# A change to a kernel

A Trainium2 kernel in raw Bass for eight cores. Each change is traced through the code before it is run; then its result is given, and at the end why.

## The inputs

From the reference program:

~~~python
D_MODEL = 1024
BATCH = 8
SEQ = 4096
DEPTH = 2
DEC_BATCH = 4
DEC_SEQ = 4096
PAST_LEN = 128
CHUNK = 128
A_HEADS = 4
A_HEAD_DIM = 128
A_WIDTH = A_HEADS * A_HEAD_DIM
B_WINDOWS = (2, 4, 8, 16)
B_GROUPS = len(B_WINDOWS)
B_GROUP_DIM = 128
B_WIDTH = B_GROUPS * B_GROUP_DIM
AB_IN = 2 * A_WIDTH + B_WIDTH
AB_OUT = A_WIDTH + B_WIDTH
C_WIDTH = D_MODEL
CONV_W = 3
D_FF = -(-8 * D_MODEL // (3 * 256)) * 256
N_AB_LAYERS = (DEPTH + 1) // 2
N_C_LAYERS = DEPTH // 2
EPS = 1e-6
kernel_name = "hybrid_gmlp_pool_shortconv_encoder"
def setup_inputs(seed: int = 0) -> dict:
    key = jax.random.key(seed)
    ks = jax.random.split(key, 17)
    f32 = jnp.float32
    nrm = lambda k, shape, scale: jax.random.normal(k, shape, f32) * scale
    return {
        "x_prompt": jax.random.normal(ks[0], (BATCH, SEQ, D_MODEL), f32),
        "x_sample": jax.random.normal(ks[1], (DEC_BATCH, DEC_SEQ, D_MODEL), f32),
        "norm_g": 1.0 + nrm(ks[2], (DEPTH, 4, D_MODEL), 0.02),
        "ab_w_in": nrm(ks[3], (N_AB_LAYERS, D_MODEL, AB_IN), D_MODEL ** -0.5),
        "ab_v_norm_g": 1.0 + nrm(ks[4], (N_AB_LAYERS, A_WIDTH), 0.02),
        "ab_w_spatial": nrm(ks[5], (N_AB_LAYERS, A_HEADS, CHUNK, CHUNK), CHUNK ** -0.5),
        "ab_b_spatial": 1.0 + nrm(ks[6], (N_AB_LAYERS, A_HEADS, CHUNK), 0.02),
        "ab_w_pool": nrm(ks[7], (N_AB_LAYERS, B_GROUPS, B_GROUP_DIM, B_GROUP_DIM), B_GROUP_DIM ** -0.5),
        "ab_pool_scale": 1.0 + nrm(ks[8], (N_AB_LAYERS, B_WIDTH), 0.02),
        "ab_w_out": nrm(ks[9], (N_AB_LAYERS, AB_OUT, D_MODEL), AB_OUT ** -0.5),
        "c_w_in": nrm(ks[10], (N_C_LAYERS, D_MODEL, 3 * C_WIDTH), D_MODEL ** -0.5),
        "c_conv_w": nrm(ks[11], (N_C_LAYERS, CONV_W, C_WIDTH), CONV_W ** -0.5),
        "c_w_out": nrm(ks[12], (N_C_LAYERS, C_WIDTH, D_MODEL), C_WIDTH ** -0.5),
        "ffn_w_gate": nrm(ks[13], (DEPTH, D_MODEL, D_FF), D_MODEL ** -0.5),
        "ffn_w_up": nrm(ks[14], (DEPTH, D_MODEL, D_FF), D_MODEL ** -0.5),
        "ffn_w_down": nrm(ks[15], (DEPTH, D_FF, D_MODEL), D_FF ** -0.5),
    }
~~~

## The kernel

This version passes the check below. Parts that the changes do not touch are left out, as marked.

~~~python
# ... lines 1 to 4 stand in the diff
from concourse.bass_utils import run_bass_kernel_spmd
F32 = mybir.dt.float32
BF16 = mybir.dt.bfloat16
AF = mybir.ActivationFunctionType
ALU = mybir.AluOpType
D = 1024
SEQ = 4096
DFF = 2816
NFF = 22
EPS = 1e-6
N_CORES = 8
FULL_TILES = [512] * 8
PART_TILES = [384, 512, 384, 384, 384]
TILE_T = FULL_TILES + PART_TILES
NT = len(TILE_T)
HALO_TILE = 8
# ... lines 21 to 24 left out
ZC0, UC0, VC0, O0, FF0, DN0, CC0, O1, FF1, DN1 = 0, 2, 4, 6, 10, 32, 40, 48, 52, 74
# ... lines 26 to 31 left out
CAST_A = 52
NDIRECT = 32
# ... lines 34 to 38 left out
def build_wsrc(inp):
# ... lines 40 to 51 left out
    def ffn(layer):
        wg, wu, wd = inp["ffn_w_gate"][layer], inp["ffn_w_up"][layer], inp["ffn_w_down"][layer]
        for f in range(NFF):
            g = _pack_k(wg, ar(128 * f, 128 * f + 128)).reshape(128, 8, 128)
            u = _pack_k(wu, ar(128 * f, 128 * f + 128)).reshape(128, 8, 128)
            parts.append(np.concatenate([g, u], axis=2).reshape(128, 2048))
        for i in range(8):
            parts.append(_pack_k(wd, ar(128 * i, 128 * i + 128)))
# ... lines 60 to 91 left out
NWSP = 1028
# ... lines 93 to 100 left out
def core_plan(core):
# ... lines 102 to 106 left out
    tiles = []
# ... lines 108 to 116 left out
        self.sem, self.step, self.count, self.value = None, step, 0, {}
    def tick(self, *key):
        self.count += self.step
        self.value[key] = self.count
        return self.step
    def at(self, *key):
        return self.value.get(key, 1)
# ... lines 124 to 126 left out
    def then_inc(self, sem, by):
        return self
    def wait_ge(self, sem, value):
        return self
# ... lines 131 to 134 left out
def advance(steps, k):
    for _ in range(k):
        if next(steps, "end") == "end":
            return
def finish_steps(steps):
    for _ in steps:
        pass
SIG_NAMES = ("group", "evac", "rstd", "square", "vn", "tap0", "fold", "xg", "sqsum", "scaled", "resid", "pooled",
             "stats", "shift", "mixed", "gated", "ffh", "cvprod", "conv1", "conv2", "convd", "edge", "cast", "setup",
             "pedge", "ends", "pconst", "ppart", "pleft", "halocol")
# ... lines 145 to 147 left out
LAST = NT - 1
MIX_AT, OUT_AT = 5, 7
N1_SLOT = [8, 8, 9, 9, 10, 10, 11, 11, 13, 13, 13, 14, 14, 15, 15, 16, 16, 18]
# ... lines 151 to 156 stand in the diff
        if n < NT:
# ... lines 158 to 168 stand in the diff
            uses += [(DN0 + i, ("o", 1, n, i)) for i in range(8)]
        if 0 <= n - 1 < NT:
            uses += [(CC0 + k, ("c", n - 1, k, 0)) for k in range(8)]
        if 0 <= n - 2 < NT:
            uses += [(O1 + s, ("o", 2, n - 2, 2 * s + 1)) for s in range(4)]
    for n in range(NT):
        uses += [(FF1 + f, ("p", 1, n, f)) for f in range(NFF)]
# ... lines 176 to 179 left out
def build_nc():
# ... lines 181 to 185 left out
    wsp_d = nc.dram_tensor("wsp", [128, NWSP], F32, kind="ExternalInput").ap()
    ice_d = nc.dram_tensor("ice", [128, NT * 64], F32, kind="ExternalInput").ap()
    wbf = nc.dram_tensor("wbf", [SLAB_OFF[-1]], BF16).ap()
    width = lambda t: TILE_T[t] + int(t == HALO_TILE)
# ... lines 190 to 194 left out
    def sb(name, shape, dt):
        return es.enter_context(nc.sbuf_tensor(name, shape, dt))
    with es:
        XW = 544
        XA = [sb(f"XA{s}", [128, 8, XW], F32) for s in range(2)]
        X2 = sb("X2", [128, 8, 512], F32)
        X = [XA[0], XA[1], X2]
        XG = [sb(f"XG{s}", [128, 8, XW], BF16) for s in range(3)]
# ... lines 203 to 209 left out
        RING = sb("RG", [128, 46 * 256], BF16)
# ... lines 211 to 232 left out
        PS = es.enter_context(nc.psum_tensor("PS", [128, 8, 512], F32))
# ... lines 234 to 240 left out
        cst_in, wsp_in = dma_sem("cst_in"), dma_sem("wsp_in")
# ... lines 242 to 262 left out
        WP = WSPB[:, 512:1024].rearrange("p (g d) -> p g d", g=4)
        WSH = WSPB[:, 1024:1028]
# ... lines 265 to 271 stand in the diff
        G = lambda idx, c: CST[:, C_G + idx * 8 + c: C_G + idx * 8 + c + 1]
        CW = lambda k, c: CST[:, C_CW + k * 8 + c: C_CW + k * 8 + c + 1]
# ... lines 274 to 276 left out
        nchunk = lambda t: TILE_T[t] // 128 + int(t == HALO_TILE)
        zparts = lambda t: [(0, TILE_T[t] + (32 if t == HALO_TILE else 16))] if TILE_T[t] < 500 else [(0, 264), (264, 528)]
        zlast = lambda t: len(zparts(t)) - 1
        oute = lambda k, t: width(t) if k < 2 else TILE_T[t]
        USES = ring_plan()
        flat_x = lambda x, n: x[:, :, :].rearrange("p a b -> p (a b)").bitcast(BF16)[:, 0:256 * n]
        AREA = {"RG": (RING[:, :], 46), "X2": (flat_x(X2, 32), 32), "XA0": (flat_x(XA[0], 34), 34),
                "CB": (CBB[:, :, :].rearrange("p a b -> p (a b)"), 32),
# ... lines 285 to 291 stand in the diff
        place, before, first, lies_in = [], [], [], []
        area, pos, owner, seen = "RG", 0, {}, set()
        for k, (j, key) in enumerate(USES):
            n = SLAB_COLS[j] // 256
            allowed = areas(j, key[2] if key[0] in "opg" else key[1])
            if area not in allowed:
                area, pos = "RG", 0
# ... lines 299 to 307 left out
            first.append(j < NDIRECT and j not in seen)
            seen.add(j)
            pos += n
        last_in = {a: max(k for k in range(len(USES)) if lies_in[k] == a) for a in AREA}
# ... lines 312 to 317 stand in the diff
        rot = 0
        for k in n_first:
            cols = SLAB_COLS[USES[k][0]]
# ... lines 321 to 332 left out
        bank_of = {}
# ... lines 334 to 344 left out
        def tensor_program(pe):
# ... lines 346 to 363 left out
            def sums(sq, q, n, bankno, freed, key):
# ... lines 365 to 367 left out
                pe.matmul(PS[:, bankno, 0:n], ONES[:, :], sq[:, 4 * q, 0:n], start=q == 0, stop=q == 1).then_inc(
                    group.sem, group.tick("s", *key, q))
            post_freed, pre_freed = [None], [None]
            def n1_sum(t, h, q):
                sums(SQ, q, tile_width(t) // 2, POST, post_freed[0], ("n1", t, h))
                if q == 1:
                    post_freed[0] = ("n1", t, h)
# ... lines 375 to 378 left out
            def post_sum(k, t, q):
                sums(SQ, q, oute(k, t), POST, post_freed[0], ("post", k, t))
                if q == 1:
                    post_freed[0] = ("post", k, t)
            def pre_sum(k, t, q):
                sums(SQP, q, oute(k, t), PRE, pre_freed[0], ("pre", k, t))
                if q == 1:
                    pre_freed[0] = ("pre", k, t)
            def zvu(n):
                xg = XG[0]
# ... lines 389 to 395 left out
                                pe.wait_ge(xg_ready.sem, xg_ready.at("n1", n, kc))
# ... lines 397 to 429 left out
            def cin(c, chunks):
                xg = XG[0]
# ... lines 432 to 459 left out
            def out_group(k, t, i, s3, col, nk, rhs):
                b = bank(("o", k, t, i), evac, "id", k, t, i)
                Te = oute(k, t)
                for kc in range(nk):
                    if i == 0:
# ... lines 465 to 471 left out
                        elif k == 2:
                            if kc == 0:
                                pe.wait_ge(ends.sem, ends.at("last", t))
                            pe.wait_ge(convd.sem, convd.at(t, kc))
# ... lines 476 to 480 left out
                        else:
                            pe.wait_ge(ffh.sem, ffh.at(1, t, kc))
                    ins = pe.matmul(PS[:, b, 0:Te], s3[:, kc, col:col + 128], rhs(kc), start=kc == 0, stop=kc == nk - 1)
                ins.then_inc(group.sem, group.tick("o", k, t, i))
            def out(k, t):
                Te = oute(k, t)
                for i in range(8):
# ... lines 488 to 495 left out
                    else:
                        s3 = slab_ready((DN0 if k == 1 else DN1) + i, t).rearrange("p (k c) -> p k c", k=NFF)
                        out_group(k, t, i, s3, 0, NFF, lambda kc: Hc[kc][:, 0:Te])
# ... lines 499 to 508 stand in the diff
                        for kc in range(8):
                            if l == 1 and f == 0 and u == 0 and kc % 4 == 0:
                                pe.wait_ge(g3_in[t % 2][kc // 4], 16 * (t // 2 + 1))
                            if l == 0 and f == 0 and u == 0:
                                pe.wait_ge(xg_ready.sem, xg_ready.at("pre", 0, t, kc))
# ... lines 514 to 520 stand in the diff
                    if i == 1:
                        post_sum(*key, 1)
                    if i == 17:
# ... lines 524 to 530 stand in the diff
            def fold_pool():
                for s in range(4):
                    k = use_of[O0 + s, 0]
                    s3 = place[k].rearrange("p (k c) -> p k c", k=8)
                    pe.wait_ge(cast.sem, cast.at(k, 1))
                    if s == 0:
                        pe.wait_ge(setup.sem, setup.at("wsp", 1))
                        pe.wait_ge(rstd.sem, rstd.at("wp", 3))
                    for gg in range(2):
                        b = bank(("f", s, gg), fold, k, gg)
                        for i in range(2):
                            ins = pe.matmul(PS[:, b, 256 * i:256 * i + 256], WP[:, 2 * gg + i, :], s3[:, 2 * gg + i, :],
# ... lines 543 to 563 stand in the diff
                            post_sum(0, n, 1)
                        if f in PRE_SUMS:
                            pre_sum(0, n, PRE_SUMS.index(f))
                    if n + 1 < NT:
                        n1_sums(n + 1, f)
            for n in range(NT):
                for i, _ in enumerate(out(1, n)):
# ... lines 571 to 594 left out
        def scalar_program(act):
# ... lines 596 to 607 left out
            def n1(t):
                HW = tile_width(t) // 2
                for h in range(2):
                    sl = slice(h * HW, h * HW + HW)
                    for c in range(8):
                        if h == 0:
                            act.wait_ge(x_in[t % 2][c], 16 * (t // 2 + 1))
                        s = sq_slot(SQ, c, ("n1", t, h))
                        act.activation(out=s[:, 0:HW], in_=XA[t % 2][:, c, sl], func=AF.Square, scale=1.0, bias=0.0).then_inc(
                            square.sem, square.tick("n1", t, h, c))
                        yield
                    act.wait_ge(group.sem, group.at("s", "n1", t, h, 1))
                    if t > 0:
                        act.wait_ge(xg_ready.sem, xg_ready.at("n1", t - 1, 7))
                    root(RS1[:, sl], PS[:, POST, 0:HW], HW, ("n1", t, h))
                    yield
            def zvu(n):
# ... lines 625 to 674 left out
            def cin(c, chunks):
                T, Te = TILE_T[c], width(c)
                for k in chunks:
# ... lines 678 to 689 left out
                    if k >= 2:
                        act.wait_ge(convd.sem, convd.at(c, k - 2))
                        act.wait_ge(ends.sem, ends.at("ec", c, k - 2))
                    elif c > 0:
                        act.wait_ge(ends.sem, ends.at("ec", c - 1, 7))
                        act.wait_ge(convd.sem, convd.at(c - 1, 7))
                    elif k == 0:
                        act.wait_ge(ffh.sem, ffh.at(0, LAST, NFF - 1))
                    act.activation(out=GB[r][:, 0:T], in_=PS[:, bank_of.get(("c", c, k, 0), 2), 0:T], func=AF.Copy).then_inc(
# ... lines 699 to 704 left out
            def out(k, t):
                Te = oute(k, t)
                for i in range(8):
# ... lines 708 to 710 left out
                    act.activation(out=s[:, 0:Te], in_=PS[:, b, 0:Te], func=AF.Square, scale=1.0, bias=0.0).then_inc(
# ... lines 712 to 723 left out
            def post_root(k, t):
                Te = oute(k, t)
                act.wait_ge(group.sem, group.at("s", "post", k, t, 1))
                if r1_last[0] is not None:
                    act.wait_ge(scaled.sem, scaled.at(*r1_last[0], 7))
                r1_last[0] = (k, t)
                root(R1[:, 0:Te], PS[:, POST, 0:Te], Te, ("post", k, t))
            def pre_squares(k, t):
                Te = oute(k, t)
                for c in range(8):
                    act.wait_ge(resid.sem, resid.at(k, t, c))
                    s = sq_slot(SQP, c, ("pre", k, t))
                    act.activation(out=s[:, 0:Te], in_=x_now(k, t, c), func=AF.Square, scale=1.0, bias=0.0).then_inc(
                        square.sem, square.tick("pre", k, t, c))
                    yield
            def pre_root(k, t):
                Te = oute(k, t)
                act.wait_ge(group.sem, group.at("s", "pre", k, t, 1))
                if r2_last[0] is not None:
                    act.wait_ge(xg_ready.sem, xg_ready.at("pre", *r2_last[0], 7))
                r2_last[0] = (k, t)
# ... lines 745 to 765 stand in the diff
                    s3 = place[k].rearrange("p (k c) -> p k c", k=8)
                    for gg in range(2):
                        act.wait_ge(group.sem, group.at("f", s, gg))
                        act.activation(out=s3[:, 2 * gg:2 * gg + 2, :],
                                       in_=PS[:, bank_of.get(("f", s, gg), 2), :].rearrange("p (k c) -> p k c", k=2),
                                       func=AF.Copy).then_inc(fold.sem, fold.tick(k, gg))
            finish_steps(n1(0))
            act.wait_ge(cst_in, 16)
            act.wait_ge(wsp_in, 16)
            for g in range(4):
                act.activation(out=WSPB[:, 512 + 128 * g:640 + 128 * g], in_=WSPF[:, 512 + 128 * g:640 + 128 * g],
                               func=AF.Identity, scale=CST[:, C_PSC + g:C_PSC + g + 1], bias=0.0).then_inc(
# ... lines 778 to 798 stand in the diff
                        post_root(0, n)
                    advance(steps, N1_SLOT.count(f))
                    if n < NT and CHAIN_AT + 2 <= f < CHAIN_AT + 10:
                        advance(squares, 1)
                    if n < NT and f == PRE_ROOT:
                        pre_root(0, n)
            def conv_and_out(n):
                key = (1, n) if n < NT else (2, LAST - 2)
                ci = cin(n - 1, range(8))
                squares = pre_squares(*key)
                for k in range(8):
                    advance(ci, 1)
                    if k == 0:
                        post_root(*key)
                    advance(ci, 2)
                    if k > 0:
                        advance(squares, 1)
# ... lines 816 to 822 stand in the diff
                o = out(1, n)
                if behind_down(n):
                    post_root(*behind_down(n))
                    squares = pre_squares(*behind_down(n))
                    for some in (2, 3, 3):
                        advance(squares, some)
# ... lines 829 to 836 left out
            squares = pre_squares(2, LAST - 1)
# ... lines 838 to 843 left out
            for n in range(NT):
                fs = ffn(1, n)
# ... lines 846 to 848 left out
                else:
                    post_root(2, LAST)
                    squares = pre_squares(2, LAST)
# ... lines 852 to 860 left out
        def vector_program(dve):
# ... lines 862 to 873 left out
            def xn_out(t):
                W = tile_width(t)
                for c in range(8):
                    if c == 0:
                        dve.wait_ge(cst_in, 16)
                        dve.wait_ge(rstd.sem, rstd.at("n1", t, 1))
                        if t > 0:
                            dve.wait_ge(group.sem, group.at("vlast", t - 1))
                    dve.scalar_tensor_tensor(out=XG[0][:, c, 0:W], in0=XA[t % 2][:, c, 0:W], scalar=G(0, c),
                                             in1=RS1[:, 0:W], op0=ALU.mult, op1=ALU.mult).then_inc(
                                                 xg_ready.sem, xg_ready.tick("n1", t, c))
                    yield
            def n1_quads(t):
                for h in range(2):
                    for _ in quads(SQ, ("n1", t, h), tile_width(t) // 2):
                        yield
# ... lines 890 to 945 left out
            def mix(n):
                T = TILE_T[n]
                nj = T // 128
                for h in range(4):
# ... lines 950 to 969 left out
                    dve.tensor_tensor(out=AB[h][:, 0:Te], in0=fb[:, 0:Te], in1=H[:, h, 0:Te], op=ALU.mult).then_inc(
                        gated.sem, gated.tick(n, h))
                    yield
            def scale(k, t, c):
# ... lines 974 to 977 left out
                dve.tensor_tensor(out=H[:, c, 0:Te], in0=H[:, c, 0:Te], in1=R1[:, 0:Te], op=ALU.mult).then_inc(
# ... lines 979 to 992 left out
            def chain(k, t):
                pre = quads(SQP, ("pre", k, t), oute(k, t)) if k < 3 else iter(())
                for c in range(9):
                    if c < 8:
                        scale(k, t, c)
                        yield
                    if c >= 1:
                        add(k, t, c - 1)
                        yield
                    if c in (3, 5, 7):
                        advance(pre, 1)
                finish_steps(pre)
                yield
            def xg_out(k, t):
                Te = oute(k, t)
                xg = XG[1 + t % 2] if k == 0 else XG[0] if k == 1 else XG[1]
                for c in range(8):
                    if c == 0:
                        dve.wait_ge(rstd.sem, rstd.at("pre", k, t))
                        if k == 0 and t >= 2:
                            dve.wait_ge(group.sem, group.at("p", 0, t - 2, NFF - 1))
                        elif k == 1:
                            dve.wait_ge(group.sem, group.at("c", t - 1, 7, 0) if t else group.at("vlast", LAST))
                        elif k == 2 and t == 0:
                            dve.wait_ge(group.sem, group.at("p", 0, LAST, NFF - 1))
                    if k == 2 and t > 0 and c % 4 == 0:
                        dve.wait_ge(g3_out[c // 4], 16 * t)
                    dve.scalar_tensor_tensor(out=xg[:, c, 0:Te], in0=x_now(k, t, c), scalar=G(OUT_GPRE[k], c),
# ... lines 1021 to 1033 stand in the diff
                    else:
                        if f == 0:
                            dve.wait_ge(group.sem, group.at("o", 3, t - 1, 7) if t else group.at("o", 1, LAST, 7))
                        to = Hc[f][:, 0:Te]
# ... lines 1038 to 1045 stand in the diff
                for k in [*chunks, last + 1]:
                    if k <= last:
                        r = k % 2
                        dve.wait_ge(group.sem, group.at("c", c, k, 2))
                        dve.wait_ge(evac.sem, evac.at("cC", c, k))
                        if k >= 2:
                            dve.wait_ge(tap0.sem, tap0.at(c, k - 2))
                            dve.wait_ge(ends.sem, ends.at("ec", c, k - 2))
                        elif c > 0:
                            dve.wait_ge(ends.sem, ends.at("ec", c - 1, 7))
                        dve.tensor_tensor(out=TT[r][:, 0:Te], in0=PS[:, bank_of.get(("c", c, k, 2), 2), 0:Te],
                                          in1=GC[:, 0:Te], op=ALU.mult).then_inc(cvprod.sem, cvprod.tick(c, k))
                        yield
                    if k > chunks[0]:
# ... lines 1060 to 1062 left out
                        dve.scalar_tensor_tensor(out=CV[r][:, 1:T - 1], in0=TT[r][:, 1:T - 1], scalar=CW(1, d),
                                                 in1=CV[r][:, 1:T - 1], op0=ALU.mult, op1=ALU.add).then_inc(
# ... lines 1065 to 1067 left out
                        dve.scalar_tensor_tensor(out=CV[r][:, 1:T - 1], in0=TT[r][:, 2:T], scalar=CW(2, d),
                                                 in1=CV[r][:, 1:T - 1], op0=ALU.mult, op1=ALU.add).then_inc(
# ... lines 1070 to 1073 left out
                        if d == 0:
# ... lines 1075 to 1078 left out
                            else:
                                for h in range(4):
                                    dve.wait_ge(h_out[h], 16 * h_stores(h, LAST))
                        dve.tensor_tensor(out=CB[c % 2][:, d, 1:T - 1], in0=GB[r][:, 1:T - 1], in1=CV[r][:, 1:T - 1],
                                          op=ALU.mult).then_inc(convd.sem, convd.tick(c, d))
                        yield
            def edge_before(t, k):
                last = 1 - t % 2
                Tp = TILE_T[t - 1]
                if k == 0:
                    dve.wait_ge(ends.sem, ends.at("last", t - 1))
                dve.wait_ge(cvprod.sem, cvprod.at(t, k))
                dve.scalar_tensor_tensor(out=TMP[:, 0, k:k + 1], in0=TT[k % 2][:, 0:1], scalar=CW(2, k),
                                         in1=PL[last][:, k:k + 1], op0=ALU.mult, op1=ALU.add).then_inc(
                                             edge.sem, edge.tick("sum", t, k))
                dve.wait_ge(edge.sem, edge.at("sum", t, k))
                dve.tensor_tensor(out=CB[last][:, k, Tp - 1:Tp], in0=TMP[:, 0, k:k + 1], in1=EC[last][:, k, 5:6],
                                  op=ALU.mult).then_inc(edge.sem, edge.tick(t - 1, k))
            cast_done = [0]
            def cast_to(slab):
                while cast_done[0] < len(n_first) and USES[n_first[cast_done[0]]][0] < min(slab, NDIRECT):
                    k = n_first[cast_done[0]]
                    if before[k] is not None:
                        dve.wait_ge(group.sem, group.at(*USES[before[k]][1]))
                        if first[before[k]]:
                            m = store_no[USES[before[k]][0]]
                            dve.wait_ge(wb_out[m % 4], 16 * (m // 4 + 1))
                    npc = stage_of[k, 0][3]
                    for i in range(npc):
                        h, m, w, _ = stage_of[k, i]
                        dve.wait_ge(stage_in[h], 16 * m)
# ... lines 1110 to 1134 stand in the diff
                n1_sums, xn = (n1_quads(n + 1), xn_out(n + 1)) if n + 1 < NT else (iter(()), iter(()))
                for f, _ in enumerate(fs, OUT_AT):
                    advance(n1_sums, N1_PAIRS.count(f))
# ... lines 1138 to 1181 left out
            for n in range(NT):
                fs = ffn(1, n)
# ... lines 1184 to 1196 left out
        def pool_program(pool):
            cast_next = [NDIRECT]
            def cast_dram(last):
                while cast_next[0] < last:
                    j = cast_next[0]
                    g = [i for i, (lo, hi) in enumerate(CAST_GROUPS) if lo <= j < hi][0]
                    lo, hi = SLAB_OFF[j], SLAB_OFF[j + 1]
                    pool.dma_start(out=wbf[lo:hi].rearrange("(p c) -> p c", p=128),
                                   in_=wsrc[lo:hi].rearrange("(p c) -> p c", p=128)).then_inc(cast_dma[g], 16)
                    cast_next[0] += 1
# ... lines 1207 to 1228 left out
            def end_columns(c, chunks):
                T = TILE_T[c]
                s = c % 2
                for k in chunks:
# ... lines 1233 to 1242 left out
                    pool.tensor_copy(out=EC[s][:, k, 4:6], in_=GB[r][:, 0:T:T - 1]).then_inc(
                        ends.sem, ends.tick("ec", c, k))
            def edges(t):
# ... lines 1246 to 1249 left out
                pool.wait_ge(ends.sem, ends.at("ec", t, 7))
                pool.tensor_tensor(out=tm(1), in0=e(0), in1=CW8(1), op=ALU.mult).then_inc(ppart.sem, ppart.tick(1, t))
                pool.tensor_tensor(out=tm(2), in0=e(1), in1=CW8(2), op=ALU.mult).then_inc(ppart.sem, ppart.tick(2, t))
# ... lines 1253 to 1255 left out
                if t not in SEG_FIRST or t == HALO_TILE:
                    if t == HALO_TILE:
                        pool.tensor_scalar(out=tm(3), in0=HAL[:, :], scalar1=MASK[0], scalar2=None, op0=ALU.mult).then_inc(
                            ppart.sem, ppart.tick(4, t))
                        pool.wait_ge(ppart.sem, ppart.at(4, t))
                        pool.tensor_tensor(out=tm(3), in0=tm(3), in1=CW8(0), op=ALU.mult).then_inc(
                            ppart.sem, ppart.tick(5, t))
                    else:
                        pool.tensor_tensor(out=tm(3), in0=EC[1 - s][:, :, 3], in1=CW8(0), op=ALU.mult).then_inc(
# ... lines 1265 to 1272 left out
                else:
                    for h in range(4):
                        pool.wait_ge(h_out[h], 16 * h_stores(h, LAST))
                pool.tensor_tensor(out=CB[s][:, :, 0], in0=tm(1), in1=e(4), op=ALU.mult).then_inc(
                    ppart.sem, ppart.tick(7, t))
                pool.tensor_tensor(out=tm(4), in0=e(2), in1=CW8(0), op=ALU.mult).then_inc(ppart.sem, ppart.tick(8, t))
                pool.tensor_tensor(out=PL[s][:, :], in0=e(3), in1=CW8(1), op=ALU.mult).then_inc(
# ... lines 1280 to 1284 left out
                if t in SEG_LAST:
                    if t > HALO_TILE:
                        pool.tensor_scalar(out=tm(3), in0=HAL[:, :], scalar1=MASK[1], scalar2=None, op0=ALU.mult).then_inc(
                            ppart.sem, ppart.tick(10, t))
                        pool.wait_ge(ppart.sem, ppart.at(10, t))
                        pool.tensor_tensor(out=tm(3), in0=tm(3), in1=CW8(2), op=ALU.mult).then_inc(
# ... lines 1291 to 1295 left out
                    pool.tensor_tensor(out=CB[s][:, :, T - 1], in0=PL[s][:, :], in1=e(5), op=ALU.mult).then_inc(
                        ends.sem, ends.tick("last", t))
                else:
                    pool.tensor_copy(out=tm(4), in_=tm(1)).then_inc(ends.sem, ends.tick("last", t))
# ... lines 1300 to 1306 stand in the diff
            def store_x(k, t, h):
                pool.wait_ge(resid.sem, resid.at(k, t, 4 * h + 3))
                c = slice(4 * h, 4 * h + 4)
                if k == 0:
                    pool.dma_start(out=x1d[t][:, c, :], in_=XA[t % 2][:, c, 8:8 + width(t)]).then_inc(x1_out[t % 2][h], 16)
                elif k == 2:
                    pool.dma_start(out=x3d[t][:, c, :], in_=X[t % 3][:, c, 0:TILE_T[t]]).then_inc(x3_out[t % 3][h], 16)
                else:
                    pool.dma_start(out=yout[t].rearrange("p (c w) -> p c w", c=8)[:, c, :],
                                   in_=X[1 + t % 2][:, c, 0:TILE_T[t]]).then_inc(y_out[t % 2][h], 16)
            def store_g3(t, h):
                pool.wait_ge(xg_ready.sem, xg_ready.at("pre", 2, t, 4 * h + 3))
# ... lines 1319 to 1331 stand in the diff
                if n < NT and n >= 3:
                    for h in range(2):
                        store_x(2, n - 3, h)
# ... lines 1335 to 1359 left out
        def sync_program(sp):
            def load_x(t, c):
                W = tile_width(t)
                if t >= 2:
                    sp.wait_ge(x1_out[t % 2][c // 4], 16 * (t // 2))
                    if c == 0:
                        sp.wait_ge(xg_ready.sem, xg_ready.at("pre", 0, t - 2, 7))
                sp.dma_start(out=XA[t % 2][:, c, 0:W], in_=xin[t].rearrange("p (c w) -> p c w", c=8)[:, c, :]).then_inc(
                    x_in[t % 2][c], 16)
                if c == 7:
                    if t >= 2 and t - 2 in SEG_FIRST + SEG_LAST:
                        sp.wait_ge(pedge.sem, pedge.at(t - 2, 3))
                    sp.dma_start(out=ICE[t % 2][:, :], in_=ice_d[:, t * 64:t * 64 + 64]).then_inc(ice_in[t % 2], 16)
            def load_x1(t, h):
# ... lines 1374 to 1378 left out
                elif t == 2:
                    sp.wait_ge(group.sem, group.at(*USES[last_in["X2"]][1]))
# ... lines 1381 to 1384 left out
                sp.dma_start(out=X[t % 3][:, c, 0:width(t)], in_=x1d[t][:, c, :]).then_inc(x1_in[t % 3][h], 16)
# ... lines 1386 to 1392 left out
            def load_g3(t, h):
# ... lines 1394 to 1398 left out
                else:
                    sp.wait_ge(group.sem, group.at(*USES[last_in["XG2"]][1]))
                sp.wait_ge(g3_out[h], 16 * (t + 1))
                sp.dma_start(out=XG[2 - 2 * (t % 2)][:, c, 0:TILE_T[t]], in_=g3d[t][:, c, :]).then_inc(
                    g3_in[t % 2][h], 16)
            def load_x3(t, h):
# ... lines 1405 to 1412 left out
                sp.dma_start(out=X[1 + t % 2][:, c, 0:TILE_T[t]], in_=x3d[t][:, c, :]).then_inc(x3_in[t % 2][h], 16)
            def stage(k):
                j = USES[k][0]
                for i in range(stage_of[k, 0][3]):
                    h, _, w, _ = stage_of[k, i]
# ... lines 1418 to 1420 left out
            def store_slab(k):
                j = USES[k][0]
                m = store_no[j]
                if O0 <= j < FF0:
                    sp.wait_ge(fold.sem, fold.at(k, 1))
                sp.wait_ge(cast.sem, cast.at(k, stage_of[k, 0][3] - 1))
                if m >= 4:
                    sp.wait_ge(wb_out[m % 4], 16 * (m // 4))
                sp.dma_start(out=flat(wbf, j), in_=place[k]).then_inc(wb_out[m % 4], 16)
            def load(k):
# ... lines 1431 to 1433 left out
                elif lies_in[k] == "XG2":
                    sp.wait_ge(group.sem, group.at("p", 0, LAST - 1, NFF - 1))
# ... lines 1436 to 1441 left out
                if before[k] is not None:
                    sp.wait_ge(group.sem, group.at(*USES[before[k]][1]))
# ... lines 1444 to 1449 left out
                else:
                    g = [i for i, (lo, hi) in enumerate(CAST_GROUPS) if lo <= j < hi][0]
                    sp.wait_ge(cast_dma[g], 16 * (CAST_GROUPS[g][1] - CAST_GROUPS[g][0]))
                sp.dma_start(out=place[k], in_=flat(wbf, j)).then_inc(ring_in[k % NRS], 16)
# ... lines 1454 to 1478 stand in the diff
                if t == LAST and j in (FF0 + 14, FF0 + 16):
                    load_x1(0, (j - FF0 - 14) // 2)
# ... lines 1481 to 1499 left out
        for _ in range(2):
# ... lines 1501 to 1512 left out
def prepare_core_inputs(core, xall, inp, wsrc):
    tiles = core_plan(core)
# ... lines 1515 to 1554 left out
~~~

## The check

Each version is built for the chip and then run in the instruction-level simulator with its race detector on. The run must end, and the outputs must be finite and agree with the reference within bounds. A version can fail by a data race, a semaphore race, a deadlock, NaN or inf, wrong values, a read of memory that it has not written, or a refusal by the build. The simulator fills memory that was never written with NaN and refuses most reads of bytes that still belong to an earlier tile.

## Change 1, to the kernel above

~~~diff
--- before.py
+++ after.py
@@ -1,4 +1,5 @@
 import contextlib
+import itertools
 import numpy as np
 import concourse.bass as bass
 import concourse.mybir as mybir
@@ -151,6 +152,14 @@
 N1_SUMS = {(0, 0): 11, (0, 1): 13, (1, 0): 16, (1, 1): 18}
 N1_PAIRS = [8, 9, 10, 11, 13, 14, 15, 16]
 CHAIN_AT, PRE_SUMS, PRE_ROOT, XN_AT, XG_AT = 8, (15, 19), 19, 19, 21
+def fed(n):
+    return () if n < 2 else (0, 1) if n == 2 else (n - 1,)
+def chunk_no(t, f):
+    return 2 * f + t if t < 2 else NFF * t + f
+def chunk_at(u):
+    return (u % 2, u // 2) if u < 2 * NFF else (u // NFF, u % NFF)
+def pair_no(t, p):
+    return 2 * p + t if t < 2 else 11 * t + p
 def ring_plan():
     uses = []
     for n in range(NT + 1):
@@ -158,11 +167,11 @@
             uses += [(ZC0 + s, ("z", n, 2 * s + 1)) for s in range(2)]
             uses += [(UC0 + s, ("ulast", n, s)) for s in range(2)]
             uses += [(VC0 + s, ("vlast", n)) for s in range(2)]
-        if n > 0:
+        if fed(n):
             uses += [(FF0 + f, ("p", 0, n - 1, f)) for f in range(OUT_AT)]
         if n < NT:
             uses += [(O0 + s, ("o", 0, n, 2 * s + 1)) for s in range(4)]
-        if n > 0:
+        if fed(n):
             uses += [(FF0 + f, ("p", 0, n - 1, f)) for f in range(OUT_AT, NFF)]
     for n in range(NT + 2):
         if n < NT:
@@ -265,7 +274,7 @@
         WSPF = H[:, 0:3, :].rearrange("p a b -> p (a b)")
         STG = [X2[:, 2 * h:2 * h + 2, :].rearrange("p a b -> p (a b)") for h in range(4)]
         HPART = (0, 6, 12, 17, NFF)
-        h_stores = lambda s, t: sum(p % 4 == s for p in range(11 * (t + 1)))
+        h_stores = lambda s, t: sum(p % 4 == s for p in range(11 * (max(t, 1) + 1)))
         FT = [CV[0], CV[1], TT[0], TT[1], GB[0], GB[1]]
         FB = [GC, R2]
         POST, PRE = 0, 1
@@ -285,7 +294,7 @@
                 "XG2": (XG[2][:, :, :].rearrange("p a b -> p (a b)"), 17)}
         def areas(j, t):
             if j < DN0:
-                return ("RG", "X2") if (t >= 2 if j < FF0 else t >= 1) else ("RG",)
+                return ("RG", "X2") if (t >= 3 if j < FF0 else t >= 2) else ("RG",)
             if j < FF1:
                 return ("RG", "XG2") if t < LAST - (j >= O1) else ("RG",)
             return ("RG", "CB", "XA0") if t >= 1 else ("RG", "CB")
@@ -312,6 +321,8 @@
         use_of = {}
         for k, (j, key) in enumerate(USES):
             use_of[j, key[2] if key[0] in "opg" else key[1]] = k
+        for f in range(NFF):
+            use_of[FF0 + f, 0] = use_of[FF0 + f, 1]
         n_first = [k for k in range(len(USES)) if first[k]]
         store_no = {USES[k][0]: i for i, k in enumerate(n_first)}
         stage_of, stage_uses = {}, [0] * 4
@@ -499,10 +510,10 @@
                     if i == 5 and (k, t) != (2, LAST):
                         post_sum(k, t, 0)
                     yield
-            def ffn(l, t):
-                Te = width(t) if l == 0 else TILE_T[t]
-                xg = XG[1 + t % 2] if l == 0 else XG[2 - 2 * (t % 2)]
-                for f in range(NFF):
+            def ffn(l, *tiles):
+                for f, t in itertools.product(range(NFF), tiles):
+                    Te = width(t) if l == 0 else TILE_T[t]
+                    xg = XG[1 + t % 2] if l == 0 else XG[2 - 2 * (t % 2)]
                     s3 = slab_ready((FF0 if l == 0 else FF1) + f, t).rearrange("p (k c) -> p k c", k=8)
                     for u in range(2):
                         b = bank(("gp"[u], l, t, f), *((ffh, l, t, f) if u else (evac, "silu", l, t, f)))
@@ -514,7 +525,8 @@
                             ins = pe.matmul(PS[:, b, 0:Te], s3[:, kc, u * 128:u * 128 + 128], xg[:, kc, 0:Te],
                                             start=kc == 0, stop=kc == 7)
                         ins.then_inc(group.sem, group.tick("gp"[u], l, t, f))
-                    yield
+                    if t == tiles[-1]:
+                        yield
             def conv_and_out(n):
                 key = (1, n) if n < NT else (2, LAST - 2)
                 for i, _ in enumerate(cin(n - 1, range(8))):
@@ -524,7 +536,7 @@
                         pre_sum(*key, 0)
                 if n >= 2:
                     for i, _ in enumerate(out(2, n - 2)):
-                        if i == 2:
+                        if i == 4:
                             pre_sum(*key, 1)
                 else:
                     pre_sum(*key, 1)
@@ -543,21 +555,31 @@
                                             start=True, stop=True)
                         ins.then_inc(group.sem, group.tick("f", s, gg))
             pe.wait_ge(pconst.sem, pconst.at("ones"))
-            for h in range(2):
-                for q in range(2):
-                    n1_sum(0, h, q)
+            def n1_all(t):
+                for h in range(2):
+                    for q in range(2):
+                        n1_sum(t, h, q)
+            n1_all(0)
             for n in range(NT + 1):
-                fs = ffn(0, n - 1) if n > 0 else iter(range(NFF))
+                fs = ffn(0, *fed(n)) if fed(n) else iter(())
                 if n < NT:
-                    finish_steps(zvu(n))
+                    for i, _ in enumerate(zvu(n)):
+                        if n == 1 and i == 0:
+                            post_sum(0, 0, 1)
+                        if n in (1, 2) and i in (8, 11):
+                            pre_sum(0, n - 1, (i - 8) // 3)
+                if n == 0:
+                    n1_all(1)
+                    fold_pool()
                 advance(fs, MIX_AT)
                 if n < NT:
-                    if n == 0:
-                        fold_pool()
                     mix(n)
                 advance(fs, OUT_AT - MIX_AT)
                 if n < NT:
                     finish_steps(out(0, n))
+                if n == 1:
+                    post_sum(0, 1, 1)
+                    n1_all(2)
                 for f, _ in enumerate(fs, OUT_AT):
                     if n < NT:
                         if f == OUT_AT:
@@ -745,21 +767,20 @@
                 if k == 0:
                     act.wait_ge(gated.sem, gated.at(t, 3))
                 root(R2[:, 0:Te], PS[:, PRE, 0:Te], Te, ("pre", k, t))
-            def ffn(l, t):
-                Te = width(t) if l == 0 else TILE_T[t]
-                for f in range(NFF):
+            def ffn(l, *tiles):
+                for f, t in itertools.product(range(NFF), tiles):
+                    Te = width(t) if l == 0 else TILE_T[t]
+                    u = chunk_no(t, f) if l == 0 else NFF * t + f
                     act.wait_ge(group.sem, group.at("g", l, t, f))
-                    if f >= 6:
-                        act.wait_ge(ffh.sem, ffh.at(l, t, f - 6))
-                    elif f == 0:
-                        if t > 0:
-                            act.wait_ge(ffh.sem, ffh.at(l, t - 1, NFF - 1))
-                        elif l == 1:
-                            act.wait_ge(convd.sem, convd.at(LAST, 7))
-                            act.wait_ge(ends.sem, ends.at("ec", LAST, 7))
-                    act.activation(out=FT[f % 6][:, 0:Te], in_=PS[:, bank_of.get(("g", l, t, f), 2), 0:Te], func=AF.Silu,
+                    if u >= 6:
+                        act.wait_ge(ffh.sem, ffh.at(l, *(chunk_at(u - 6) if l == 0 else divmod(u - 6, NFF))))
+                    elif l == 1 and f == 0:
+                        act.wait_ge(convd.sem, convd.at(LAST, 7))
+                        act.wait_ge(ends.sem, ends.at("ec", LAST, 7))
+                    act.activation(out=FT[u % 6][:, 0:Te], in_=PS[:, bank_of.get(("g", l, t, f), 2), 0:Te], func=AF.Silu,
                                    scale=1.0, bias=0.0).then_inc(evac.sem, evac.tick("silu", l, t, f))
-                    yield
+                    if t == tiles[-1]:
+                        yield
             def fold_pool():
                 for s in range(4):
                     k = use_of[O0 + s, 0]
@@ -778,21 +799,36 @@
                                    rstd.sem, rstd.tick("wp", g))
             act.wait_ge(rstd.sem, rstd.at("wp", 3))
             for n in range(NT + 1):
-                fs = ffn(0, n - 1) if n > 0 else iter(range(NFF))
+                fs = ffn(0, *fed(n)) if fed(n) else iter(())
                 if n < NT:
-                    finish_steps(zvu(n))
+                    z = zvu(n)
+                    if n in (1, 2):
+                        squares = pre_squares(0, n - 1)
+                        advance(z, 2)
+                        if n == 1:
+                            post_root(0, 0)
+                        advance(z, 6)
+                        for _ in range(8):
+                            advance(squares, 1)
+                            advance(z, 1)
+                        pre_root(0, n - 1)
+                    finish_steps(z)
                     vs = vnorm(n)
                     advance(vs, 1)
                     for _ in range(MIX_AT):
                         advance(fs, 1)
                         advance(vs, 1)
                     if n == 0:
+                        finish_steps(n1(1))
                         fold_pool()
                     advance(fs, OUT_AT - MIX_AT)
                     finish_steps(out(0, n))
                     squares = pre_squares(0, n)
                 else:
                     advance(fs, OUT_AT)
+                if n == 1:
+                    post_root(0, 1)
+                    finish_steps(n1(2))
                 steps = n1(n + 1) if n + 1 < NT else iter(())
                 for f, _ in enumerate(fs, OUT_AT):
                     if n < NT and f == OUT_AT:
@@ -816,7 +852,7 @@
                 finish_steps(ci)
                 finish_steps(squares)
                 o = out(2, n - 2) if n >= 2 else iter(())
-                advance(o, 4)
+                advance(o, 5)
                 pre_root(*key)
                 finish_steps(o)
             for n in range(NT):
@@ -1021,13 +1057,14 @@
                                              in1=R2[:, 0:Te], op0=ALU.mult, op1=ALU.mult).then_inc(
                                                  xg_ready.sem, xg_ready.tick("pre", k, t, c))
                     yield
-            def ffn(l, t):
-                Te = width(t) if l == 0 else TILE_T[t]
-                for f in range(NFF):
+            def ffn(l, *tiles):
+                for f, t in itertools.product(range(NFF), tiles):
+                    Te = width(t) if l == 0 else TILE_T[t]
+                    u = chunk_no(t, f) if l == 0 else NFF * t + f
                     if l == 0:
                         if t == 0:
                             cast_to(FF0 + (min(f + 4, OUT_AT) if f < OUT_AT else f + 4))
-                        p = 11 * t + f // 2
+                        p = pair_no(t, f // 2)
                         if f % 2 == 0 and p >= 4:
                             dve.wait_ge(h_out[p % 4], 16 * (p // 4))
                         to = HS[:, (2 * p + f % 2) % 8, 0:Te]
@@ -1038,8 +1075,9 @@
                     dve.wait_ge(group.sem, group.at("p", l, t, f))
                     dve.wait_ge(evac.sem, evac.at("silu", l, t, f))
                     dve.tensor_tensor(out=to, in0=PS[:, bank_of.get(("p", l, t, f), 2), 0:Te],
-                                      in1=FT[f % 6][:, 0:Te], op=ALU.mult).then_inc(ffh.sem, ffh.tick(l, t, f))
-                    yield
+                                      in1=FT[u % 6][:, 0:Te], op=ALU.mult).then_inc(ffh.sem, ffh.tick(l, t, f))
+                    if t == tiles[-1]:
+                        yield
             def cin(c, chunks):
                 T, Te = TILE_T[c], width(c)
                 last = chunks[-1]
@@ -1110,25 +1148,43 @@
                         dve.tensor_copy(out=place[k][:, i * w:i * w + w], in_=STG[h][:, 0:w]).then_inc(
                             cast.sem, cast.tick(k, i))
                     cast_done[0] += 1
+            sums = n1_quads(0)
+            advance(sums, 4)
+            cast_to(ZC0 + 1)
+            finish_steps(sums)
+            cast_to(ZC0 + 2)
+            finish_steps(xn_out(0))
+            cast_to(UC0 + 2)
             dve.wait_ge(wsp_in, 16)
             dve.tensor_copy(out=WSPB[:, 0:512], in_=WSPF[:, 0:512]).then_inc(setup.sem, setup.tick("wsp", 0))
             dve.tensor_copy(out=WSPB[:, 1024:NWSP], in_=WSPF[:, 1024:NWSP]).then_inc(setup.sem, setup.tick("wsp", 1))
-            finish_steps(n1_quads(0))
-            finish_steps(xn_out(0))
             cast_to(VC0 + 2)
             for n in range(NT + 1):
-                fs = ffn(0, n - 1) if n > 0 else iter(range(NFF))
+                fs = ffn(0, *fed(n)) if fed(n) else iter(())
                 if n < NT:
+                    if n in (1, 2):
+                        finish_steps(chain(0, n - 1))
                     finish_steps(pool(n))
-                    cast_to(O0 + 2 if n == 0 else FF0 + 1)
+                    if n in (0, 2):
+                        cast_to(FF0 + 1 if n else O0 + 2)
                     finish_steps(vstats(n))
-                    cast_to(O0 + 4 if n == 0 else FF0 + 3)
+                    if n in (0, 2):
+                        cast_to(FF0 + 3 if n else O0 + 4)
+                    if n == 0:
+                        finish_steps(n1_quads(1))
+                    if n in (1, 2):
+                        finish_steps(xg_out(0, n - 1))
                     advance(fs, MIX_AT)
                     finish_steps(mix(n))
                     advance(fs, OUT_AT - MIX_AT)
-                    if n == 1:
+                    if n == 0:
+                        finish_steps(xn_out(1))
+                    if n == 2:
                         cast_to(FF0 + OUT_AT + 2)
                     finish_steps(quads(SQ, ("post", 0, n), width(n)))
+                    if n == 1:
+                        finish_steps(n1_quads(2))
+                        finish_steps(xn_out(2))
                     pre, xg = quads(SQP, ("pre", 0, n), width(n)), xg_out(0, n)
                 else:
                     advance(fs, OUT_AT)
@@ -1300,7 +1356,7 @@
             pool.memset(ONES[:, :], 1.0 / D).then_inc(pconst.sem, pconst.tick("ones"))
             pool.wait_ge(cst_in, 16)
             def store_h(t, p):
-                q = 11 * t + p
+                q = pair_no(t, p)
                 pool.wait_ge(ffh.sem, ffh.at(0, t, 2 * p + 1))
                 pool.dma_start(out=h0d[t][:, 2 * p:2 * p + 2, :], in_=HS[:, 2 * q % 8:2 * q % 8 + 2, 0:width(t)]).then_inc(
                     h_out[q % 4], 16)
@@ -1319,13 +1375,16 @@
                 c = slice(4 * h, 4 * h + 4)
                 pool.dma_start(out=g3d[t][:, c, :], in_=XG[1][:, c, 0:TILE_T[t]]).then_inc(g3_out[h], 16)
             for n in range(NT + 1):
+                if n in (1, 2):
+                    for h in range(2):
+                        store_x(0, n - 1, h)
                 if n < NT:
                     pool_edges(n)
-                for p in range(11):
-                    if n > 0:
-                        store_h(n - 1, p)
-                    if n >= 2 and p in (2, 7):
-                        cast_dram(min(NDIRECT + 2 * (n - 2) + p // 5 + 1, CAST_A))
+                for p in range(11 if fed(n) else 0):
+                    for t in fed(n):
+                        store_h(t, p)
+                    if n >= 3 and p in (2, 7):
+                        cast_dram(min(NDIRECT + 2 * (n - 3) + p // 5 + 1, CAST_A))
                     if n < NT and p in (6, 8):
                         store_x(0, n, (p - 6) // 2)
             for n in range(NT + 2):
@@ -1454,25 +1513,30 @@
             sp.dma_start(out=CST[:, :], in_=cst_d[:, :]).then_inc(cst_in, 16)
             for c in range(8):
                 load_x(0, c)
-            sp.dma_start(out=WSPF[:, 0:NWSP], in_=wsp_d[:, :]).then_inc(wsp_in, 16)
             waiting = []
             for k in range(len(USES)):
                 if first[k]:
                     stage(k)
                     waiting.append(k)
-                    if len(waiting) > 2:
+                    if len(waiting) > 4:
                         store_slab(waiting.pop(0))
                 else:
-                    while waiting:
+                    while waiting and ((before[k] or 0) >= waiting[0] or any(USES[w][0] == USES[k][0] for w in waiting)):
                         store_slab(waiting.pop(0))
                     load(k)
                 j, key = USES[k]
                 t = key[2] if key[0] in "opg" else key[1]
+                if t == 0 and j == ZC0 + 1:
+                    sp.dma_start(out=WSPF[:, 0:NWSP], in_=wsp_d[:, :]).then_inc(wsp_in, 16)
+                if t == 0 and UC0 <= j < O0:
+                    load_x(1, 2 * (j - UC0))
+                    load_x(1, 2 * (j - UC0) + 1)
+                if t == 1 and O0 <= j < FF0:
+                    load_x(2, 2 * (j - O0))
+                    load_x(2, 2 * (j - O0) + 1)
                 if FF0 + 3 <= j < FF0 + 7 and t + 2 < NT:
                     load_x(t + 2, j - FF0 - 3)
-                if O0 <= j < O0 + 4 and t < LAST:
-                    if t == 0:
-                        load_x(1, j - O0)
+                if O0 <= j < FF0 and 2 <= t < LAST:
                     load_x(t + 1, j - O0 + 4)
                 if t == LAST and FF0 + 9 <= j < FF0 + 13:
                     load_h(0, j - FF0 - 9)
~~~

### Trace

Step 1. Hunks in order.
- `itertools` import; `fed`, `chunk_no`, `chunk_at`, `pair_no`: new indexing. `fed(0)` and `fed(1)` are empty, `fed(2)=(0,1)`, then `(n-1,)`.
- `ring_plan`: FF0 slabs first appear at n=2, with key `("p",0,1,f)`.
- `h_stores`: tiles 0 and 1 are counted together. `areas`: X2 is allowed one tile later. `use_of[FF0+f,0]` becomes an alias.
- PE: `ffn(l, *tiles)` interleaves two tiles; sums move into `zvu(1)`, `zvu(2)`; `n1_all(1)`, `n1_all(2)` are issued early; `pre_sum(*key,1)` moves from i==2 to i==4.
- ACT: the same move of roots, squares and `n1`; FT is indexed by `u % 6`; `advance(o,5)`.
- DVE: HS slot by `pair_no`; new prologue casts; chain, `xg_out`, `xn_out` move; casts of FF0 move to n=2.
- Pool: `store_h` by `pair_no`, `store_x` early, `cast_dram` shifted.
- Sync: WSPF load moved, `load_x` moved, `len(waiting) > 4`, and stores before a load are flushed only under a condition.

Step 2. HS slots and `h_out`. Pairs at n=2 run q=0,1,2,..,21 with `2 * p + t`; tile 2 begins at `11*2`=22. DVE waits `h_out[p % 4], 16 * (p // 4)`, the stores of pairs 0..q-4 on that semaphore, and pool stores in the same order p, then t. Pool pauses at p=6 for `resid(0,2,3)` after storing q=12,13. DVE needs q=14 only at f=18. ACT squares tile 2's residual chunk 3 at f=13, so that residual is meant well before f=18; the DVE lines that pace the chain are left out. No cycle is visible here.

Step 3. FT slots. `u` is 2f+t for tiles 0 and 1, 44 for tile 2 f=0. ACT waits `ffh.at(chunk_at(u-6))`: u=6 gives (0,0), u=7 gives (1,0), u=44 gives chunk 38, which is (0,19). DVE emits ffh in u order, so each slot's last reader is covered.

Step 4. XG and RS1. Tiles 0 and 1 hold XG[1] and XG[2]. `xg_out(0,2)` waits `group.at("p",0,0,21)`; `xn_out(1)` waits `vlast` 0 and `rstd` n1(1). `n1(2)` waits `xg_ready n1 1 7` before its root. `load_x(2,0)` waits `x1_out[0][0]` 16 and `xg_ready pre 0 0 7`, both produced early in n=1. All closed by those waits.

Step 5. Sums inside `zvu`. PE places `pre_sum` at i=8 and i=11, while ACT interleaves eight squares with eight evacuation steps. Whether this can stall depends on the step counts of the two `zvu` bodies, which are left out. This remains open.

Step 6. Sync prologue. Is each ring store issued before the cast that overwrites its slab? Each direct slab is 2048 columns, 8 units; RG has 46, so five slots, and a use k reuses the slot of k-5 while only RG is allowed. DVE's cast of k contains `if first[before[k]]` then `dve.wait_ge(wb_out[m % 4], 16 * (m // 4 + 1))`: it needs the store of k-5. n=0 has uses k=0..9. With `len(waiting) > 4`, staging k=4 pops 0, k=5 pops 1, up to k=9 popping 5. Cast 5 needs store 0, issued after stage 4. In this steady run the rule holds: the store of k-5 follows stage(k-1).

Step 7. n=1, uses 10..19, none first. waiting=[6,7,8,9]. k=10 has before 5, so nothing is popped; k=11 has before 6 and pops 6; k=12, 13 and 14 pop 7, 8 and 9. Fold and cast of those are produced in n=0. The list is empty afterwards.

Step 8. n=2. `MIX_AT, OUT_AT = 5, 7`, so z,u,v are 20..25, FF0+0..6 are 26..32, O is 33..36, FF0+7.. is 37... `areas` gives RG alone here, since t=2 is below 3 and t=1 is below 2.
- k=26..29 fill waiting; k=30 pops 26, k=31 pops 27, k=32 pops 28. waiting=[29,30,31,32].
- k=33: before is 28, not >= 29; no pop.
- k=34: before 29, pops 29. k=35 pops 30. k=36 pops 31. waiting=[32].
- k=37 is first: stage(37), waiting=[32,37], length 2, no store. k=38: [32,37,38], no store.
- k=39: stage(39), then length 4, no store. k=40: stage(40), length 5, store 32 at last.

Step 9. Can sync reach stage(40)? `STG` is four pieces, each `X2[:, 2 * h:2 * h + 2, :]`, 2x512=1024 fp32 columns. A 2048-column slab fills at least two pieces, so the four hold two slabs. The slabs 37 and 38 take all four once casts 31 and 32 free them. stage(39) cannot overwrite a piece before cast(37) has read it. The lines in `stage` that make this wait are left out; the capacity alone requires it, or the pieces would be overwritten under the cast.

Step 10. Cast(37). DVE gets there by `cast_to(FF0 + OUT_AT + 2)` at n==2. before[37]=32, which is FF0+6, key `("p",0,1,6)`; PE can reach that. Then `first[32]` holds, so m=`store_no[16]`=16 and DVE waits `wb_out[0]` >= 16*5=80. Stores on that semaphore are m=0,4,8,12,16, and m=16 is use 32 itself. Its store is issued only after stage(40).

Step 11. The cycle: cast(37) on DVE waits for the store of 32; the store of 32 sits behind stage(39) and stage(40) on the sync queue; stage(39) waits for cast(37). Sync executes its waits in program order, so nothing lets the store overtake. Formerly any load ran `while waiting: store_slab(...)`, so the O loads flushed every F slab before staging resumed. The new condition leaves exactly the last one, 32. Could the same-slab clause pop it? At k=33..36 the slabs are O0..O3, not FF0+6; no.

Step 12. Is the slot arithmetic dependable? Lines 299 to 307 are left out, but a contiguous 8-unit slab at 40 would end at 48, beyond 46, so five slots follow; 37 and 32 both fall in slot 2.

Step 13. Weighing. The moved sums are an unresolved place. The staging cycle holds on every schedule: DVE, then PE, ACT and pool wait behind it in n=2. A race or wrong value would need that point to be passed, or an earlier fault, and none was found in n=0 or n=1. The forecast is a hang in iteration n=2.

Verdict before the run: it deadlocks (chance of passing: 7 in 100).

### Result

The version deadlocked.

~~~text
DeadlockException: Deadlock detected!
simulate(): machine quiescent with 5 timeline(s) still parked — deadlock:
  Core 0: DVE waits for SP, SP waits for DVE.
  Core 0: DVE is stuck at I-32086 (EventSemaphore, just before kernel.py:1148): wb0 (Sem208) is 64 and must be >= 80. SP I-42187 (DMACopy, kernel.py:1488) would add 16, but comes 10 instructions after I-42177, where SP is stuck; 3 more instructions would add to it.
  Core 0: SP is stuck at I-42177 (EventSemaphore, just before kernel.py:1479): s_cast (Sem122) is 34 and must be >= 35. DVE I-32088 (TensorCopy, kernel.py:1148) would add 1, but comes 2 instructions after I-32086, where DVE is stuck; 29 more instructions would add to it.
  Core 0: ACT is stuck at I-25016 (EventSemaphore, just before kernel.py:733): s_group (Sem100) is 138 and must be >= 140. PE I-1190 (Matmult, kernel.py:379) would add 1, but comes 1 instruction after I-1189, where PE is stuck; 2220 more instructions would add to it.
  Core 0: PL is stuck at I-40563 (EventSemaphore, just before kernel.py:1361): s_ffh (Sem116) is 14 and must be >= 15. DVE I-32124 (TensorTensor, kernel.py:1077) would add 1, but comes 38 instructions after I-32086, where DVE is stuck; 557 more instructions would add to it.
  Core 0: PE is stuck at I-1189 (EventSemaphore, just before kernel.py:379): s_sqsum (Sem108) is 60 and must be >= 63. DVE I-32098 (TensorTensor, kernel.py:902) would add 1, but comes 12 instructions after I-32086, where DVE is stuck; 641 more instructions would add to it.
~~~

## Trying a fix

Steps 8 to 11 found this fault. DVE parked on wb0 (64, needs 80) is cast(37) waiting for the fifth store, slab use 32; SP parked on s_cast (34, needs 35) likely is stage(39), ahead of that store. SP must store before[k] once k is staged, and likely drain the queue before a load into X2.

~~~diff
--- before.py
+++ after.py
@@ -1519,8 +1519,9 @@
                     stage(k)
                     waiting.append(k)
-                    if len(waiting) > 4:
+                    while len(waiting) > 4 or (before[k] is not None and before[k] >= waiting[0]):
                         store_slab(waiting.pop(0))
                 else:
-                    while waiting and ((before[k] or 0) >= waiting[0] or any(USES[w][0] == USES[k][0] for w in waiting)):
+                    while waiting and (lies_in[k] == "X2" or (before[k] or 0) >= waiting[0] or
+                                       any(USES[w][0] == USES[k][0] for w in waiting)):
                         store_slab(waiting.pop(0))
                     load(k)
~~~

Stage(37) is now followed by store 32, which needs only cast(32), whose own slot was stored earlier; cast(37) then frees its pieces for stage(39). From use 38 on, the length rule keeps pace. Before the first load into X2, which holds the staging pieces, the last stores wait for their casts, which need nothing later from SP. The risk is a second fault past n=2, in the moved sums or the shared h_out counts, which this hang hid. Chance of passing: 77 in 100.

The patched version passed the check.

The run confirms that the hang is gone and that no second fault stopped the check; nothing was run on a chip. The patch cures the fault and keeps the lazier flushing elsewhere. "SP must store before[k] once k is staged" is too narrow: any point before `stage(39)` would do. Store 32 also waits for `wb_out[0]` to reach 64, not for cast(32) alone; the message shows that count already reached. The `X2` clause guesses at left-out lines, was never tested alone, and may give up some laziness before those loads.

## Why change 1 failed

The rule is in DVE's cast code: if `first[before[k]]` holds, the cast of use k waits for the store of `before[k]`. SP executes its waits in program order, so that store has to be issued before any staging that waits for the same cast. Until the change, every load ran `while waiting: store_slab(...)`, so the O loads emptied the list, the slab FF0+6 (use 32 in the new plan) included, before staging resumed. A chip would hang too: the Trainium skill's page "Debugging Trainium Hangs" lists unsatisfiable semaphore waits as a cause (not run).

The trace in hindsight. Steps 8 to 11 decided the case and hold. Step 9 rested on the left-out wait in `stage`, argued from the four pieces, and step 12 on left-out placement lines; the message agrees with both: the 17 slabs of uses 0 to 9 and 26 to 32, at two pieces each, give `s_cast` 34, so the 35 that SP needs is the first piece of cast(37). Step 5's doubt is settled: DVE is already at the n=2 casts, past `xg_out(0, n - 1)` for tiles 0 and 1, which waits on the roots those sums feed. The patched version passed, so no fault that the check can see lay behind the hang.

To carry over. When a change makes queued write-backs lazier, check for every staged slab that the store of the ring place it will overwrite is issued before any staging on the same queue that waits for that slab's cast, especially where loads interrupt a run of staging.
